# A change to a kernel

A Trainium2 kernel in Tile for eight cores. Each change is traced through the code before it is run; then its result is given, and at the end why.

## The inputs

From the reference program:

~~~python
D_MODEL = 2048
BATCH = 1
SEQ = 256
DEPTH = 1
GRID_W = 64
CTX_LEN = 256
SSM_HEADS = 32
SSM_HEAD_DIM = 64
D_SSM = SSM_HEADS * SSM_HEAD_DIM
SSM_GROUPS = 8
D_STATE = 128
CONV_W = 5
CHUNK = 128
D_CONV_CH = D_SSM + 2 * SSM_GROUPS * D_STATE
ATTN_HEADS = 16
KV_HEADS = 4
HEAD_DIM = 128
D_ATTN = ATTN_HEADS * HEAD_DIM
D_KV = KV_HEADS * HEAD_DIM
ROPE_THETA = 10000.0
Q_BLOCK = 128
D_FF = -(-(8 * D_MODEL) // (3 * 256)) * 256
N_MOD = 6
EPS = 1e-6
PROJ_SIZES = (D_SSM, D_CONV_CH, 2 * SSM_HEADS, D_ATTN, D_KV, D_KV, 2 * D_MODEL)
D_IN = sum(PROJ_SIZES)
kernel_name = 'hybrid_ssd_gqa_prefix_dit_block'
_drawn_inputs = setup_float32
def setup_float32(seed: int = 0) -> dict:
    key = jax.random.key(0)
    ks = jax.random.split(key, 24)
    f32 = jnp.float32
    def nrm(k, shape, fan_in, gain=1.0):
        return jax.random.normal(k, shape, f32) * (gain * fan_in ** -0.5)
    dt0 = jnp.exp(jax.random.uniform(ks[9], (DEPTH, 2, SSM_HEADS), f32,
                                     minval=float(np.log(1e-3)), maxval=float(np.log(1e-1))))
    dt_bias = dt0 + jnp.log(-jnp.expm1(-dt0))
    a_log = jnp.log(jax.random.uniform(ks[10], (DEPTH, 2, SSM_HEADS), f32, minval=1.0, maxval=16.0))
    return {
        'x': jax.random.normal(ks[0], (BATCH, SEQ, D_MODEL), f32),
        'c': jax.random.normal(ks[1], (BATCH, D_MODEL), f32),
        'ctx': jax.random.normal(ks[2], (BATCH, CTX_LEN, D_MODEL), f32),
        'c_ctx': jax.random.normal(ks[3], (D_MODEL,), f32),
        'w_mod': nrm(ks[4], (DEPTH, D_MODEL, N_MOD * D_MODEL), D_MODEL, 0.5),
        'b_mod': 0.02 * jax.random.normal(ks[5], (DEPTH, N_MOD * D_MODEL), f32),
        'norm1': 1.0 + 0.05 * jax.random.normal(ks[6], (DEPTH, D_MODEL), f32),
        'w_in': nrm(ks[7], (DEPTH, D_MODEL, D_IN), D_MODEL),
        'conv_w': nrm(ks[8], (DEPTH, CONV_W, D_CONV_CH), CONV_W),
        'conv_b': 0.02 * jax.random.normal(ks[11], (DEPTH, D_CONV_CH), f32),
        'dt_bias': dt_bias,
        'a_log': a_log,
        'd_skip': 1.0 + 0.1 * jax.random.normal(ks[12], (DEPTH, SSM_HEADS), f32),
        'ssm_norm': 1.0 + 0.05 * jax.random.normal(ks[13], (DEPTH, D_SSM), f32),
        'q_norm': 1.0 + 0.05 * jax.random.normal(ks[14], (DEPTH, HEAD_DIM), f32),
        'k_norm': 1.0 + 0.05 * jax.random.normal(ks[15], (DEPTH, HEAD_DIM), f32),
        'w_ssm_br': nrm(ks[16], (DEPTH, D_SSM, D_MODEL), D_SSM),
        'w_attn_br': nrm(ks[17], (DEPTH, D_ATTN, D_MODEL), D_ATTN),
        'w_o': nrm(ks[18], (DEPTH, D_MODEL, D_MODEL), D_MODEL),
        'norm2': 1.0 + 0.05 * jax.random.normal(ks[19], (DEPTH, D_MODEL), f32),
        'w_ffn_in': nrm(ks[20], (DEPTH, D_MODEL, 2 * D_FF), D_MODEL),
        'w_ffn_out': nrm(ks[21], (DEPTH, D_FF, D_MODEL), D_FF),
    }
def setup_float32(seed=0):
    import zlib
    import numpy as np
    out = dict(_drawn_inputs(seed))
    spreads = {}
    factors = {'ctx': 3.717,
     'norm1': 4.533,
     'conv_b': 8.0,
     'd_skip': 8.0,
     'ssm_norm': 6.292,
     'q_norm': 8.0,
     'k_norm': 8.0,
     'norm2': 3.816}
    for name, (base, spread) in spreads.items():
        noise = np.random.default_rng([zlib.crc32(name.encode()), seed]).standard_normal(out[name].shape)
        drawn = base * np.exp(spread * noise) if base else spread * noise
        out[name] = __import__('jax').numpy.asarray(drawn.astype(out[name].dtype))
    for name, factor in factors.items():
        out[name] = (out[name] * factor).astype(out[name].dtype)
    return out
def setup_inputs():
    return {k: jnp.asarray(v).astype(jnp.bfloat16) for k, v in setup_float32(0).items()}
~~~

## The kernel

This version passes the check below. Parts that the changes do not touch are left out, as marked.

~~~python
import ml_dtypes
import numpy as np
import concourse.bass as bass
from concourse import mybir
F32 = mybir.dt.float32
BF = mybir.dt.bfloat16
I32 = mybir.dt.int32
AF = mybir.ActivationFunctionType
ALU = mybir.AluOpType
C8 = ("core_a", "core_b", "hbm")
GROUPS = [list(range(8))]
EPS = 1e-6
KB = 1024
def input_shard_spec():
    return {
        "x": (None, None, C8),
        "ctx": (None, None, C8),
        "norm1": (None, C8),
        "norm2": (None, C8),
        "ssm_norm": (None, C8),
        "dt_bias": (None, None, C8),
        "a_log": (None, None, C8),
# ... lines 23 to 28 left out
def _tables():
    s = np.arange(256)
    inv = np.power(np.float32(10000.0), -np.arange(32, dtype=np.float32) / np.float32(32)).astype(np.float32)
    ang = np.stack([(s // 64).astype(np.float32)[:, None] * inv, (s % 64).astype(np.float32)[:, None] * inv], axis=1)
    cos, sin = np.cos(ang).astype(np.float32), np.sin(ang).astype(np.float32)
    cf = np.stack([cos, cos], axis=2).reshape(256, 128)
    sf = np.stack([-sin, sin], axis=2).reshape(256, 128)
    rope = np.concatenate([cf, sf], axis=1).reshape(2, 128, 256).transpose(1, 0, 2)
    i = np.arange(128)
    u, t = i[:, None], i[None, :]
    tri = np.stack([(u <= t), (u >= t), (u > t), (u < t), np.ones((128, 128)), (u == t)], axis=1).astype(np.float32)
    return np.ascontiguousarray(rope), np.ascontiguousarray(tri).astype(ml_dtypes.bfloat16)
def kernel(tc, ins, outs):
    nc = tc.nc
    out = outs[0]
    V, S, G, T, Q = nc.vector, nc.scalar, nc.gpsimd, nc.tensor, nc.sync
# ... lines 45 to 48 left out
    pidv = nc.vector.partition_id()
    def allgather(dst, src, pattern):
        with tc.collective(replica_groups=GROUPS, shared_outs=[dst], sems=1) as cc:
            (recv,) = cc.sems
            inc = cc.remote_dma_broadcast_einops(dst, src, remote_sem=recv, repeat=pattern)
            cc.wait_inc(recv, inc, acquire=[dst])
    with tc.sbuf_pool(name="w", bufs=1) as wp, tc.sbuf_pool(name="act", bufs=1) as ap, \
            tc.sbuf_pool(name="tmp", bufs=2) as tp, tc.psum_pool(name="pmm", bufs=4) as pm, \
            tc.psum_pool(name="ptr", bufs=2) as pt, tc.psum_pool(name="psm", bufs=2) as ps:
        def mm():
            return pm.tile([128, 512], F32, tag="mm", name="mmt")
        negh = ap.tile([128, 4], F32, name="negh")
        V.memset(negh[:], -0.5)
        def rsq(o, i, n):
            w = o.shape[-1]
            V.tensor_scalar(o, i, n * EPS, None, op0=ALU.add)
            G.tensor_tensor(o, o, negh[:, 0:w], op=ALU.pow)
        def rsqv(o, i, n, sc):
            nt = tp.tile([128, 4], F32, tag="nt", name="nt")
            x, y, t = nt[:, 0:1], nt[:, 1:2], nt[:, 2:3]
            V.tensor_scalar(x, i, n * EPS, None, op0=ALU.add)
            V.tensor_scalar(y.bitcast(I32), x.bitcast(I32), 1, None, op0=ALU.logical_shift_right)
            V.tensor_scalar(y.bitcast(I32), y.bitcast(I32), -1.0, float(0x5F3759DF), op0=ALU.mult, op1=ALU.add)
            V.tensor_scalar(x, x, -0.5, None, op0=ALU.mult)
            for it_ in range(3):
                V.scalar_tensor_tensor(t, y, x, y, op0=ALU.mult, op1=ALU.mult)
                V.scalar_tensor_tensor(y if it_ < 2 else o, t, 1.5, y, op0=ALU.add, op1=ALU.mult)
            if sc != 1.0:
                V.tensor_scalar(o, o, sc, None, op0=ALU.mult)
        def sig2(o, num, th):
            V.scalar_tensor_tensor(o, th, 1.0, num, op0=ALU.add, op1=ALU.mult)
        def sm():
            return ps.tile([128, 512], F32, tag="sm", name="smt")
        sent = []
        SYNC = mybir.DependencyInfo(mybir.DependencyClass.Sync, mybir.DependencyReason.DATA)
        ET = mybir.EngineType
        def after(ins_, on):
            tc.add_manual_dep(ins_.ins, on.ins.name, SYNC, reason="pace")
        def ld(dst, src, depth=2, on=None):
            ins_ = Q.dma_start(out=dst, in_=src)
            if depth and len(sent) >= depth:
                after(ins_, sent[-depth])
            if on is not None:
                after(ins_, on)
            sent.append(ins_)
        trib = ap.tile([128, 6, 128], BF, name="trib")
        sva = wp.tile([128, 128], BF, offset=129 * KB + 512, name="sva")
        svb = wp.tile([128, 128], BF, offset=129 * KB + 768, name="svb")
        svc = wp.tile([68, 128], BF, offset=130 * KB, name="svc")
        svn = wp.tile([2, 128], BF, offset=136 * KB, name="svn")
        xc = ap.tile([128, 4, 256], BF, name="xc")
        S.dma_start(out=xc[:, 2:4, :], in_=ins["x"][0, :, :].rearrange("(t p) n -> p t n", p=128))
        S.dma_start(out=sva[0:16, :], in_=ins["c"][0, :].rearrange("(k p) -> k p", p=128))
        S.dma_start(out=sva[16:32, :], in_=ins["c_ctx"][:].rearrange("(k p) -> k p", p=128))
        S.dma_start(out=xc[:, 0:2, :], in_=ins["ctx"][0, :, :].rearrange("(t p) n -> p t n", p=128))
        S.dma_start(out=sva[32:128, :], in_=ins["b_mod"][0, :].rearrange("(k p) -> k p", p=128))
        S.dma_start(out=trib[:], in_=tri_d[:])
        S.dma_start(out=svn[:], in_=ins["norm1"][0, :].rearrange("(j p) -> j p", p=128))
        rope = ap.tile([128, 2, 256], F32, name="rope")
        dtb = ap.tile([128, 8], BF, name="dtb")
        alg = ap.tile([128, 8], BF, name="alg")
        dsk = ap.tile([128, 4], BF, name="dsk")
        qkn = ap.tile([128, 2, 128], BF, name="qkn")
        wm1 = wp.tile([128, 16, 2, 256], BF, offset=76 * KB, name="wm1")
        wmod = ins["w_mod"][0, :, :].rearrange("(k p) (i n) -> p k i n", p=128, i=6)
        win = ins["w_in"][0, :, :].rearrange("(k p) n -> p k n", p=128)
        def load_cols(dst, c0, pidexpr, n, nsplit=1, on=None, depth=2):
            st = 16 // nsplit
            for kk in range(nsplit):
                ld(dst[:, kk * st:(kk + 1) * st, :], win[:, kk * st:(kk + 1) * st, bass.ds(pidexpr + c0, n)], on=on, depth=depth)
        wx = wp.tile([128, 16, 512], BF, offset=0, name="wx")
        wdt = wp.tile([128, 16, 64], BF, offset=16 * KB, name="wdt")
        wqkv = wp.tile([128, 16, 512], BF, offset=18 * KB, name="wqkv")
        wz = wp.tile([128, 16, 256], BF, offset=34 * KB, name="wz")
        wm2 = [wp.tile([128, 16, 256], BF, offset=(44 + 8 * i) * KB, name=f"wm2{i}") for i in range(4)]
# ... lines 124 to 138 left out
        idb = trib[:, 5, :]
        tri = ap.tile([128, 6, 128], F32, name="tri")
        idf = tri[:, 5, :]
        onesf = tri[:, 4, :]
        oneb = ap.tile([128, 128], BF, name="oneb")
        anegt = ap.tile([128, 8], F32, name="anegt")
        qks = ap.tile([128, 2, 128], F32, name="qks")
        ssq = ap.tile([128, 4], F32, name="ssq")
        ssg = ap.tile([128, 8, 4], F32, name="ssg")
        rx = ap.tile([128, 4], F32, name="rx")
        rdh = wp.tile([128, 4, 2, 128], BF, offset=125 * KB + 512, name="rdh")
        junk = wp.tile([128, 256], F32, offset=124 * KB + 512, name="junk")
        svx = wp.tile([128, 130], F32, offset=130 * KB + 256, name="svx")
        svy = ap.tile([128, 196], F32, name="svy")
        ssmn = ap.tile([128, 2], F32, name="ssmn")
        cvw = ap.tile([128, 6, 4], F32, name="cvw")
        bmodt = ap.tile([128, 6, 2], F32, name="bmodt")
        bmod = bmodt[:].rearrange("p i j -> p (i j)")
        norm2 = svy[:, 192:194]
        cs = ap.tile([128, 16, 4], BF, name="cs")
        cf = ap.tile([128, 16, 2], F32, name="cf")
        ce = ap.tile([128, 2, 32], F32, name="ce")
        mb = ap.tile([128, 2, 2, 2], F32, name="mb")
        hS = wp.tile([128, 2, 2, 256], BF, offset=127 * KB + 512, name="hS")
        hTj = [wp.tile([128, 8, 256], BF, offset=(108 + 4 * j) * KB, name=f"hTx{j}") for j in range(2)]
        hTc = wp.tile([128, 8, 512], BF, offset=116 * KB, name="hTc")
        with tc.manual_schedule(engines={ET.DVE, ET.PE, ET.Activation}):
# ... lines 166 to 168 left out
            svp = pt.tile([128, 1024], BF, tag="tr", name="svp")
# ... lines 170 to 183 left out
            trj = [mm(), mm()]
            def mod1(kh):
                for i in range(2):
                    for j in range(2):
                        o = kh * 16 + (i * 2 + j) * 4
                        for k in range(kh * 4, kh * 4 + 4):
                            T.matmul(mp1[:, o:o + 4], wm1[:, k, i, j * 128:(j + 1) * 128], cs[:, k, :], start=(k % 4 == 0), stop=(k % 4 == 3))
# ... lines 191 to 225 left out
            svq = pt.tile([128, 1024], BF, tag="tr", name="svq")
# ... lines 227 to 232 left out
            V.tensor_scalar(cvw[:, :, 2:4], cvs[:, :, 16:32].rearrange("p w (g k) -> p w g k", g=2)[:, :, :, bass.ds(pidv, 1)].rearrange("p w g k -> p w (g k)"), 0.5, None, op0=ALU.mult)
        def hk(k, lo, n):
            if lo < 256:
                return hTc[:, k // 2, (k % 2) * 256 + lo:(k % 2) * 256 + lo + n]
            return hTj[k % 2][:, k // 2, lo - 256:lo - 256 + n]
# ... lines 238 to 245 left out
        wg = wp.tile([128, 16, 512], BF, offset=76 * KB, name="wg")
# ... lines 247 to 251 left out
        wsab = wp.tile([128, 2, 16, 256], BF, offset=92 * KB, name="wsab")
# ... lines 253 to 256 left out
        fm = ap.tile([128, 4, 512], BF, name="fm")
        ups = {}
        for ch in range(4):
# ... lines 260 to 270 left out
            up = ups[ch]
            acc = tp.tile([128, 2, 256], F32, tag="t2k", bufs=3, name="acc")
            g0 = 1 if ch == 3 else 0
            u = up[:].rearrange("p (s t) -> p s t", s=2)
            def cw(w):
                return cvw[:, w, ch:ch + 1]
            S.activation(acc[:, g0:2, :], u[:, g0:2, :], AF.Identity, scale=cw(2), bias=cvw[:, 5, ch:ch + 1])
            for w in (0, 1, 3, 4):
                d = w - 2
                o0, o1 = max(0, -d), 256 - max(0, d)
                V.scalar_tensor_tensor(acc[:, g0:2, o0:o1], u[:, g0:2, o0 + d:o1 + d], cw(w), acc[:, g0:2, o0:o1], op0=ALU.mult, op1=ALU.add)
            ex = tp.tile([128, 512], F32, tag="t2k", bufs=3, name="ex")
            av_ = acc[:, g0:2, :].rearrange("p s t -> p (s t)")
            S.activation(ex[:, lo:512], av_, AF.Tanh)
            sig2(fm[:, ch, lo:512], av_, ex[:, lo:512])
        wds = ap.tile([128, 16, 2, 4], BF, name="wds")
        V.tensor_copy(wds[:], wdt[:].rearrange("p k (d h) -> p k d h", d=2)[:, :, :, bass.ds(pidv * 4, 4)])
        dtp = sm()
# ... lines 289 to 291 left out
        qkb = wp.tile([128, 2, 2, 3, 128], BF, offset=132 * KB + 512, name="qkb")
        kcb = wp.tile([128, 2, 2, 128], BF, offset=135 * KB + 512, name="kcb")
        vt = ap.tile([128, 4, 128], BF, name="vt")
        for i in (2, 3, 0, 1):
# ... lines 296 to 304 left out
            sq3 = tp.tile([128, 3], F32, tag="sq3", name="sq3")
            rq = tp.tile([128, 3], F32, tag="rq", name="rq")
            jk = tp.tile([128, 3, 128], F32, tag="t15", bufs=3, name="jk")
# ... lines 308 to 310 left out
            if not isx:
                kf = tp.tile([128, 128], F32, tag="ssr", name="kf")
# ... lines 313 to 315 left out
            else:
                tq = tp.tile([128, 3, 128], F32, tag="t15", bufs=3, name="tq")
                for h in range(3):
                    V.scalar_tensor_tensor(tq[:, h, :], qv[:, h, :], rq[:, h:h + 1], qks[:, h // 2, :], op0=ALU.mult, op1=ALU.mult)
                t1 = tp.tile([128, 3, 128], F32, tag="t15", bufs=3, name="t1")
                t2 = tp.tile([128, 3, 128], F32, tag="t15", bufs=3, name="t2")
                it = i - 2
                V.tensor_tensor(t1[:], tq[:], rope[:, it, 0:128].unsqueeze(1).to_broadcast([128, 3, 128]), op=ALU.mult)
                for hf in range(2):
                    def half(a, x):
                        return a.rearrange("p h (a f c) -> p h a f c", a=2, f=2)[:, :, :, x, :]
                    sn = rope[:, it, 128:256].rearrange("p (a f c) -> p a f c", a=2, f=2)[:, :, hf, :]
# ... lines 328 to 332 left out
        qT = ap.tile([128, 2, 4, 128], BF, name="qT")
        kT = ap.tile([128, 2, 512], BF, name="kT")
        for v in range(2):
            qkp = pt.tile([128, 1024], BF, tag="tr", name="qkp")
# ... lines 337 to 346 left out
        zs = ap.tile([128, 2, 256], BF, name="zs")
        zp = mm()
        for it in range(2):
            for k in range(16):
                T.matmul(zp[:, it * 256:(it + 1) * 256], hk(k, 256 + it * 128, 128), wz[:, k, :], start=(k == 0), stop=(k == 15))
        ze = tp.tile([128, 512], F32, tag="t2k", bufs=3, name="ze")
        S.activation(ze[:], zp[:], AF.Tanh, scale=0.5)
        sig2(zs[:].rearrange("p a b -> p (a b)"), zp[:], ze[:])
        dt = ap.tile([128, 4, 8], F32, name="dt")
        dta = ap.tile([128, 4, 8], F32, name="dta")
        av = ap.tile([128, 4, 8], F32, name="av")
        V.tensor_tensor(dt[:], dtp[:, 0:32].rearrange("p (i c) -> p i c", i=4), dtb[:].unsqueeze(1).to_broadcast([128, 4, 8]), op=ALU.add)
        V.tensor_scalar(dta[:], dt[:], -1.0, None, op0=ALU.mult)
        V.tensor_tensor(dta[:], dta[:], dt[:], op=ALU.min)
        S.activation(dta[:], dta[:], AF.Exp)
        S.activation(dta[:], dta[:], AF.Ln, bias=1.0)
        V.scalar_tensor_tensor(dt[:], dt[:], 0.0, dta[:], op0=ALU.max, op1=ALU.add)
        V.tensor_tensor(av[:], dt[:], anegt[:].unsqueeze(1).to_broadcast([128, 4, 8]), op=ALU.mult)
        dcp = sm()
        triF, triB, sF, sB = tri[:, 0, :], tri[:, 1, :], tri[:, 2, :], tri[:, 3, :]
        for i in range(4):
            f2 = (i == 0)
            b2 = (i == 1)
            T.matmul(dcp[:, i * 8:i * 8 + 4], sF, av[:, i, 0:4], start=True, stop=not f2)
            if f2:
                T.matmul(dcp[:, 0:4], onesf, av[:, 1, 0:4], start=False, stop=True)
            T.matmul(dcp[:, i * 8 + 4:i * 8 + 8], sB, av[:, i, 4:8], start=True, stop=not b2)
            if b2:
                T.matmul(dcp[:, 12:16], onesf, av[:, 0, 4:8], start=False, stop=True)
        for it in range(2):
            T.matmul(dcp[:, 32 + it * 8:36 + it * 8], triF, av[:, 2 + it, 0:4], start=True, stop=True)
            T.matmul(dcp[:, 36 + it * 8:40 + it * 8], triB, av[:, 2 + it, 4:8], start=True, stop=True)
        T.matmul(dcp[:, 48:64], onesf, av[:, 2:4, :].rearrange("p i c -> p (i c)"), start=True, stop=True)
        dec = ap.tile([128, 64], F32, name="dec")
        S.activation(dec[:], dcp[:, 0:64], AF.Exp)
        dtw = ap.tile([128, 4, 8], F32, name="dtw")
        V.tensor_tensor(dtw[:], dec[:, 0:32].rearrange("p (i c) -> p i c", i=4), dt[:], op=ALU.mult)
        PP = wp.tile([128, 8, 512], BF, offset=124 * KB + 512, name="PP")
        P, PT = PP[:, 0:4, :], PP[:, 4:8, :]
        mx = ap.tile([128, 4], F32, name="mx")
        sme = ap.tile([128, 4], F32, name="sme")
        scale = 128 ** -0.5
        for g in range(4):
            h, it = g // 2, g % 2
            sp = mm()
            for n, (a, b) in enumerate(((0, 0), (0, 1), (1, 0))):
                T.matmul(sp[:], qT[:, a, g, :], kT[:, b, :], start=(n == 0), stop=(n == 2))
            V.reduce_max(mx[:, g:g + 1], sp[:], axis=mybir.AxisListType.X)
            V.tensor_scalar(mx[:, g:g + 1], mx[:, g:g + 1], -scale, None, op0=ALU.mult)
            S.activation(P[:, g, :], sp[:], AF.Exp, bias=mx[:, g:g + 1], scale=scale, accum_out=sme[:, g:g + 1])
        V.reciprocal(sme[:], sme[:])
        dg = wp.tile([128, 4, 128], BF, offset=139 * KB, name="dg")
        for g in range(4):
            V.tensor_scalar(dg[:, g, :], idb, sme[:, g:g + 1], None, op0=ALU.mult)
        for kt in range(4):
            pp = mm()
            for g in range(4):
                T.matmul(pp[:, g * 128:(g + 1) * 128], P[:, g, kt * 128:(kt + 1) * 128], dg[:, g, :], start=True, stop=True)
            (S.copy if kt % 2 else V.tensor_copy)(PT[:, kt, :], pp[:])
        ao = mm()
        for kt in range(4):
            T.matmul(ao[:], vt[:, kt, :], PT[:, kt, :], start=(kt == 0), stop=(kt == 3))
        oT = ap.tile([128, 512], BF, name="oT")
        S.copy(oT[:], ao[:])
        oG = wp.tile([128, 8, 512], BF, offset=124 * KB + 512, name="oG")
        allgather(oG[:], oT[:], "R p f -> S p R f")
        xtk = ap.tile([128, 4, 256], BF, name="xtk")
        btk = ap.tile([128, 4, 128], BF, name="btk")
        xtp = pt.tile([128, 1024], BF, tag="tr", name="xtp")
        for i in range(4):
            for j in range(2):
                T.transpose(xtp[:, (i * 2 + j) * 128:(i * 2 + j + 1) * 128], fm[:, j, i * 128:(i + 1) * 128], idb)
        V.tensor_copy(xtk[:].rearrange("p a b -> p (a b)"), xtp[:])
        btp = pt.tile([128, 1024], BF, tag="tr", name="btp")
        for i in range(4):
            T.transpose(btp[:, i * 128:(i + 1) * 128], fm[:, 2, i * 128:(i + 1) * 128], idb)
        V.tensor_copy(btk[:].rearrange("p a b -> p (a b)"), btp[:, 0:512])
        def hb4(s):
            return s.unsqueeze(2).to_broadcast([128, 4, 64])
        def x4(a):
            return a.rearrange("p (h q) -> p h q", h=4)
        xw = wp.tile([128, 6, 256], BF, offset=132 * KB + 512, name="xw")
        for n, (i, d) in enumerate(((0, 0), (1, 0), (0, 1), (1, 1), (2, 0), (3, 1))):
            G.tensor_tensor(x4(xw[:, n, :]), x4(xtk[:, i, :]), hb4(dtw[:, i, d * 4:d * 4 + 4]), op=ALU.mult)
        xd = wp.tile([128, 4, 256], BF, offset=136 * KB, name="xd")
        for it in range(2):
            for d in range(2):
                V.tensor_tensor(x4(xd[:, it * 2 + d, :]), x4(xtk[:, 2 + it, :]), hb4(dt[:, 2 + it, d * 4:d * 4 + 4]), op=ALU.mult)
        xk = ap.tile([128, 2, 256], BF, name="xk")
        for it in range(2):
            G.tensor_tensor(x4(xk[:, it, :]), x4(xtk[:, 2 + it, :]), hb4(dsk[:]), op=ALU.mult)
        h0p = mm()
        for d in range(2):
            for i in range(2):
                T.matmul(h0p[:, d * 256:(d + 1) * 256], btk[:, i, :], xw[:, d * 2 + i, :], start=(i == 0), stop=(i == 1))
        sxp = mm()
        T.matmul(sxp[:, 0:256], btk[:, 2, :], xw[:, 4, :], start=True, stop=True)
        T.matmul(sxp[:, 256:512], btk[:, 3, :], xw[:, 5, :], start=True, stop=True)
        hst = ap.tile([128, 4, 256], BF, name="hst")
        S.copy(hst[:, 0:2, :].rearrange("p a b -> p (a b)"), h0p[:])
        htm = tp.tile([128, 2, 256], F32, tag="t2k", bufs=3, name="htm")
        V.tensor_tensor(x4(htm[:, 0, :]), x4(h0p[:, 256:512]), hb4(dec[:, 60:64]), op=ALU.mult)
        V.tensor_tensor(hst[:, 2, :], htm[:, 0, :], sxp[:, 256:512], op=ALU.add)
        V.tensor_tensor(x4(htm[:, 1, :]), x4(h0p[:, 0:256]), hb4(dec[:, 48:52]), op=ALU.mult)
        V.tensor_tensor(hst[:, 3, :], htm[:, 1, :], sxp[:, 0:256], op=ALU.add)
        Gm = wp.tile([128, 4, 128], BF, offset=138 * KB, name="Gm")
        M = ap.tile([128, 4, 512], BF, name="M")
        gp = sm()
        for it in range(2):
            T.matmul(gp[:, it * 128:(it + 1) * 128], fm[:, 2, 256 + it * 128:384 + it * 128], fm[:, 3, 256 + it * 128:384 + it * 128], start=True, stop=True)
        for it in range(2):
            for d in range(2):
                n = it * 2 + d
                V.tensor_tensor(Gm[:, n, :], gp[:, it * 128:(it + 1) * 128], tri[:, d, :], op=ALU.mult)
                rh = tp.tile([128, 4, 128], F32, tag="t2k", bufs=3, name="rh")
                V.tensor_tensor(rh[:], tri[:, d, :].unsqueeze(1).to_broadcast([128, 4, 128]),
                                av[:, 2 + it, d * 4:d * 4 + 4].unsqueeze(2).to_broadcast([128, 4, 128]), op=ALU.mult)
                ep = mm()
                T.matmul(ep[:], tri[:, 2 + d, :], rh[:].rearrange("p a b -> p (a b)"), start=True, stop=True)
                E = tp.tile([128, 512], BF, tag="E", name="E")
                S.activation(E[:], ep[:], AF.Exp)
                V.tensor_tensor(M[:, n, :].rearrange("p (h t) -> p h t", h=4), E[:].rearrange("p (h t) -> p h t", h=4),
                                Gm[:, n, :].unsqueeze(1).to_broadcast([128, 4, 128]), op=ALU.mult)
        yT = ap.tile([128, 2, 2, 128], BF, name="yT")
        yG = wp.tile([128, 2, 8, 256], BF, offset=132 * KB + 512, name="yG")
        for it in range(2):
# ... lines 473 to 479 left out
            CT = fm[:, 3, 256 + it * 128:384 + it * 128]
            T.matmul(yo[:, 0:256], CT, hst[:, 0 if it == 0 else 3, :], start=True, stop=True)
            T.matmul(yo[:, 256:512], CT, hst[:, 2 if it == 0 else 1, :], start=True, stop=True)
            ya = tp.tile([128, 2, 256], F32, tag="t2k", bufs=3, name="ya")
# ... lines 484 to 488 left out
            ys = tp.tile([128, 2], F32, tag="ys", name="ys")
            S.activation(ya[:, 1, :], ya[:, 0, :], AF.Square, accum_out=ys[:, 0:1])
            rsqv(ys[:, 1:2], ys[:, 0:1], 1024, 1.0)
            yb = tp.tile([128, 256], BF, tag="t5", bufs=4, name="yb")
            V.tensor_scalar(yb[:], ya[:, 0, :], ys[:, 1:2], None, op0=ALU.mult)
            ytp = pt.tile([128, 1024], BF, tag="tr", name="ytp")
# ... lines 495 to 498 left out
            allgather(yG[:, it, :, :], yT[:, it, :, :].rearrange("p j t -> p (j t)"), "R p f -> S p R f")
        sg = ap.tile([128, 4, 256], F32, name="sg")
# ... lines 501 to 511 left out
        m2 = ap.tile([128, 4, 2], F32, name="m2")
# ... lines 513 to 515 left out
        gt1h = ap.tile([128, 2], F32, name="gt1h")
        V.tensor_scalar(gt1h[:], m2[:, 0, :], 0.5, None, op0=ALU.mult)
        a2 = ap.tile([128, 2], F32, name="a2")
        V.scalar_tensor_tensor(a2[:], m2[:, 2, :], 1.0, norm2, op0=ALU.add, op1=ALU.mult)
        gdg = ap.tile([128, 2, 128], F32, name="gdg")
# ... lines 521 to 524 left out
        gt2b = ap.tile([128, 256], F32, name="gt2b")
        V.tensor_copy(gt2b[:], gbp[:, 0:256])
        xTp = pt.tile([128, 1024], BF, tag="tr", name="xTp")
        for it in range(2):
            for j in range(2):
                T.transpose(xTp[:, (j * 2 + it) * 128:(j * 2 + it + 1) * 128], xc[:, 2 + it, j * 128:(j + 1) * 128], idb)
        xT = ap.tile([128, 2, 2, 128], BF, name="xT")
        V.tensor_copy(xT[:].rearrange("p a b c -> p (a b c)"), xTp[:, 0:512])
        wo = wp.tile([128, 16, 256], BF, offset=68 * KB, name="wo")
        for kh in range(2):
            ld(wo[:, kh * 8:kh * 8 + 8, :], ins["w_o"][0, kh * 1024:kh * 1024 + 1024, :].rearrange("(k p) n -> p k n", p=128))
        wf = wp.tile([128, 16, 1408], BF, offset=0, name="wf")
# ... lines 537 to 542 left out
        w1 = wp.tile([128, 8, 5, 256], BF, offset=44 * KB, name="w1")
        w2 = wp.tile([64, 8, 256], BF, offset=64 * KB, name="w2")
# ... lines 545 to 548 left out
        mGa = wp.tile([128, 2, 8, 256], BF, offset=108 * KB, name="mGa")
        xaGa = wp.tile([128, 2, 8, 258], BF, offset=116 * KB, name="xaGa")
        hG1s = [wp.tile([128, 8, 640], BF, offset=(76, 92)[i] * KB, name=f"hG1{i}") for i in range(2)]
        hG2s = [wp.tile([64, 8, 128], BF, offset=(86 + 2 * i) * KB, name=f"hG2{i}") for i in range(2)]
        hids = [wp.tile([128, 6, 128], BF, offset=102 * KB + 1536 * i, name=f"hid{i}") for i in range(2)]
        xmks = [wp.tile([128, 256], F32, offset=(105 + i) * KB, name=f"xmk{i}") for i in range(2)]
        fGs = [wp.tile([128, 8, 256], BF, offset=(108 + 4 * i) * KB, name=f"fG{i}") for i in range(2)]
        mG, xaG, ssG, xmT, xmk = [], [], [], [], []
        oGv = oG[:].rearrange("p r (h i t) -> p r h i t", h=2, i=2)
        for th in range(2):
            bp = mm()
            for n in range(4):
                w = wsb if n < 2 else wab
                j = n % 2
                for k in range(16):
                    rhs = yG[:, th, k // 2, (k % 2) * 128:(k % 2) * 128 + 128] if n < 2 else oGv[:, k // 2, k % 2, th, :]
                    T.matmul(bp[:, n * 128:(n + 1) * 128], w[:, k, j * 128:(j + 1) * 128], rhs, start=(k == 0), stop=(k == 15))
            mt = tp.tile([128, 4, 128], F32, tag="t2k", bufs=3, name="mt")
            sig2(mt[:], bp[:].rearrange("p (n t) -> p n t", n=4), sg[:, :, th * 128:(th + 1) * 128])
            mb2 = tp.tile([128, 2, 128], BF, tag="t5", bufs=4, name="mb2")
# ... lines 569 to 572 left out
        for th in range(2):
# ... lines 574 to 577 left out
            xm = ap.tile([128, 2, 128], F32, name=f"xmT{th}")
            xa = ap.tile([128, 2, 129], BF, name=f"xa{th}")
            sqb = tp.tile([128, 2, 128], BF, tag="t5", bufs=4, name="sqb")
# ... lines 581 to 591 left out
            ssr = tp.tile([1, 128], F32, tag="ssr", name="ssr")
            V.tensor_copy(ssr[:], sp2[0:1, 0:128])
            g = ap.tile([8, 128], F32, name=f"ssG{th}")
# ... lines 595 to 603 left out
        for th in range(2):
            rp = sm()
            T.matmul(rp[:, 256:257], ssG[th][:], tri[0:8, 4, 0:1], start=True, stop=True)
            rs = tp.tile([128, 2], F32, tag="ys", name="rs")
            V.tensor_copy(rs[:, 0:1], rp[:, 256:257])
            rsqv(rs[:, 1:2], rs[:, 0:1], 2048, 1.0)
            rdg = tp.tile([128, 128], F32, tag="ssr", name="rdg")
            V.tensor_scalar(rdg[:], idf, rs[:, 1:2], 2048 ** 0.5, op0=ALU.mult, op1=ALU.mult)
            T.matmul(rp[:, 0:128], onesf, rdg[:], start=True, stop=True)
            rb = wp.tile([128, 128], F32, offset=107 * KB + 512 * th, name=f"rb{th}")
            V.tensor_copy(rb[:], rp[:, 0:128])
            hid = hids[th]
            def rhs(k):
                return xaG[th][:, k // 2, (k % 2) * 129:(k % 2) * 129 + 129]
            for i in range(6):
# ... lines 619 to 625 left out
                bs = tp.tile([128, 3], F32, tag="bs", name="bs")
                tgu = tp.tile([128, 2, 128], F32, tag="t1k", bufs=3, name="tgu")
                sl = tp.tile([128, 128], F32, tag="t5", bufs=4, name="sl")
# ... lines 629 to 644 left out
        for th in range(2):
# ... lines 646 to 651 left out
            ft = tp.tile([128, 256], F32, tag="t1k", bufs=3, name="ft")
            V.tensor_tensor(ft[:], fo[:, 0:256], gt2b[:], op=ALU.mult)
            fb = tp.tile([128, 256], BF, tag="t5", bufs=4, name="fb")
# ... lines 655 to 659 left out
~~~

## The check

Each version is built for the chip and then run in the instruction-level simulator with its race detector on. The run must end, and the outputs must be finite and agree with the reference within bounds. A version can fail by a data race, a semaphore race, a deadlock, NaN or inf, wrong values, a read of memory that it has not written, or a refusal by the build. The simulator fills memory that was never written with NaN and refuses most reads of bytes that still belong to an earlier tile. Tile gives a tile its slot at its first write; tiles of one tag take their slots in the order in which the code first writes them, while other ready work may be reordered; a deadlock over slots is found when the kernel is built.

## Change 1, to the kernel above

~~~diff
--- before.py
+++ after.py
@@ -268,29 +268,123 @@
                     ks = list(range(kp, 16, 2)) if kp < 2 else list(range(16))
                     for k in ks:
                         T.matmul(ups[c][:, t0:t0 + 256], wx[:, k, c * 128:(c + 1) * 128], hk(k, t0, 256), start=(k == 0), stop=(k == 15))
-            up = ups[ch]
-            acc = tp.tile([128, 2, 256], F32, tag="t2k", bufs=3, name="acc")
-            g0 = 1 if ch == 3 else 0
-            u = up[:].rearrange("p (s t) -> p s t", s=2)
             def cw(w):
                 return cvw[:, w, ch:ch + 1]
-            S.activation(acc[:, g0:2, :], u[:, g0:2, :], AF.Identity, scale=cw(2), bias=cvw[:, 5, ch:ch + 1])
-            for w in (0, 1, 3, 4):
-                d = w - 2
-                o0, o1 = max(0, -d), 256 - max(0, d)
-                V.scalar_tensor_tensor(acc[:, g0:2, o0:o1], u[:, g0:2, o0 + d:o1 + d], cw(w), acc[:, g0:2, o0:o1], op0=ALU.mult, op1=ALU.add)
-            ex = tp.tile([128, 512], F32, tag="t2k", bufs=3, name="ex")
-            av_ = acc[:, g0:2, :].rearrange("p s t -> p (s t)")
-            S.activation(ex[:, lo:512], av_, AF.Tanh)
-            sig2(fm[:, ch, lo:512], av_, ex[:, lo:512])
+            for t0 in (256, 0)[:1 if ch == 3 else 2]:
+                u = ups[ch][:, t0:t0 + 256]
+                acc = tp.tile([128, 256], F32, tag="cv", bufs=4, name="acc")
+                us = wp.tile([128, 256], F32, offset=(129 + (ch * 2 + t0 // 256) % 3) * KB + 512, name=f"us{ch}{t0}")
+                S.activation(acc[:], u, AF.Identity, scale=cw(2), bias=cvw[:, 5, ch:ch + 1])
+                S.copy(us[:], u)
+                for w in (0, 1, 3, 4):
+                    d = w - 2
+                    o0, o1 = max(0, -d), 256 - max(0, d)
+                    V.scalar_tensor_tensor(acc[:, o0:o1], us[:, o0 + d:o1 + d], cw(w), acc[:, o0:o1], op0=ALU.mult, op1=ALU.add)
+                ex = tp.tile([128, 256], F32, tag="cv", bufs=4, name="ex")
+                S.activation(ex[:], acc[:], AF.Tanh)
+                sig2(fm[:, ch, t0:t0 + 256], acc[:], ex[:])
         wds = ap.tile([128, 16, 2, 4], BF, name="wds")
         V.tensor_copy(wds[:], wdt[:].rearrange("p k (d h) -> p k d h", d=2)[:, :, :, bass.ds(pidv * 4, 4)])
         dtp = sm()
         for i in range(4):
             for k in range(16):
                 T.matmul(dtp[:, i * 8:i * 8 + 8], hk(k, i * 128, 128), wds[:, k, :, :].rearrange("p d h -> p (d h)"), start=(k == 0), stop=(k == 15))
-        qkb = wp.tile([128, 2, 2, 3, 128], BF, offset=132 * KB + 512, name="qkb")
-        kcb = wp.tile([128, 2, 2, 128], BF, offset=135 * KB + 512, name="kcb")
+        dt = ap.tile([128, 4, 8], F32, name="dt")
+        dta = ap.tile([128, 4, 8], F32, name="dta")
+        av = ap.tile([128, 4, 8], F32, name="av")
+        V.tensor_tensor(dt[:], dtp[:, 0:32].rearrange("p (i c) -> p i c", i=4), dtb[:].unsqueeze(1).to_broadcast([128, 4, 8]), op=ALU.add)
+        V.tensor_scalar(dta[:], dt[:], -1.0, None, op0=ALU.mult)
+        V.tensor_tensor(dta[:], dta[:], dt[:], op=ALU.min)
+        S.activation(dta[:], dta[:], AF.Exp)
+        S.activation(dta[:], dta[:], AF.Ln, bias=1.0)
+        V.scalar_tensor_tensor(dt[:], dt[:], 0.0, dta[:], op0=ALU.max, op1=ALU.add)
+        V.tensor_tensor(av[:], dt[:], anegt[:].unsqueeze(1).to_broadcast([128, 4, 8]), op=ALU.mult)
+        dcp = sm()
+        triF, triB, sF, sB = tri[:, 0, :], tri[:, 1, :], tri[:, 2, :], tri[:, 3, :]
+        def cols(o, n):
+            return dcp[:, o:o + n * 8].rearrange("p (i c) -> p i c", c=8)
+        T.matmul(cols(0, 4)[:, :, 0:4], sF, av[:, :, 0:4], start=True, stop=True)
+        T.matmul(cols(0, 4)[:, :, 4:8], sB, av[:, :, 4:8], start=True, stop=True)
+        T.matmul(cols(32, 2)[:, :, 0:4], triF, av[:, 2:4, 0:4], start=True, stop=True)
+        T.matmul(cols(32, 2)[:, :, 4:8], triB, av[:, 2:4, 4:8], start=True, stop=True)
+        T.matmul(dcp[:, 48:80], onesf, av[:].rearrange("p i c -> p (i c)"), start=True, stop=True)
+        dec = ap.tile([128, 80], F32, name="dec")
+        S.activation(dec[:], dcp[:, 0:80], AF.Exp)
+        dtw = ap.tile([128, 4, 8], F32, name="dtw")
+        V.tensor_tensor(dtw[:], dec[:, 0:32].rearrange("p (i c) -> p i c", i=4), dt[:], op=ALU.mult)
+        V.tensor_tensor(dtw[:, 0, 0:4], dtw[:, 0, 0:4], dec[:, 56:60], op=ALU.mult)
+        V.tensor_tensor(dtw[:, 1, 4:8], dtw[:, 1, 4:8], dec[:, 52:56], op=ALU.mult)
+        avh = ap.tile([128, 2, 2, 8], BF, name="avh")
+        V.tensor_copy(avh[:, 0, :, :], av[:, 2:4, :])
+        V.tensor_tensor(avh[:, 1, :, :], av[:, 2:4, :], avh[:, 0, :, :], op=ALU.subtract)
+        xtk = ap.tile([128, 4, 256], BF, name="xtk")
+        btk = ap.tile([128, 4, 128], BF, name="btk")
+        xtp = pt.tile([128, 1024], BF, tag="tr", name="xtp")
+        for i in range(4):
+            for j in range(2):
+                T.transpose(xtp[:, (i * 2 + j) * 128:(i * 2 + j + 1) * 128], fm[:, j, i * 128:(i + 1) * 128], idb)
+        V.tensor_copy(xtk[:].rearrange("p a b -> p (a b)"), xtp[:])
+        btp = pt.tile([128, 1024], BF, tag="tr", name="btp")
+        for i in range(4):
+            T.transpose(btp[:, i * 128:(i + 1) * 128], fm[:, 2, i * 128:(i + 1) * 128], idb)
+        V.tensor_copy(btk[:].rearrange("p a b -> p (a b)"), btp[:, 0:512])
+        def hb4(s):
+            return s.unsqueeze(2).to_broadcast([128, 4, 64])
+        def x4(a):
+            return a.rearrange("p (h q) -> p h q", h=4)
+        xw = wp.tile([128, 6, 256], BF, offset=132 * KB + 512, name="xw")
+        for n, (i, d) in enumerate(((0, 0), (1, 0), (0, 1), (1, 1), (2, 0), (3, 1))):
+            G.tensor_tensor(x4(xw[:, n, :]), x4(xtk[:, i, :]), hb4(dtw[:, i, d * 4:d * 4 + 4]), op=ALU.mult)
+        xd = wp.tile([128, 4, 256], BF, offset=136 * KB + 512, name="xd")
+        for it in range(2):
+            for d in range(2):
+                V.tensor_tensor(x4(xd[:, it * 2 + d, :]), x4(xtk[:, 2 + it, :]), hb4(dt[:, 2 + it, d * 4:d * 4 + 4]), op=ALU.mult)
+        xk = ap.tile([128, 2, 256], BF, name="xk")
+        for it in range(2):
+            G.tensor_tensor(x4(xk[:, it, :]), x4(xtk[:, 2 + it, :]), hb4(dsk[:]), op=ALU.mult)
+        h0p = mm()
+        for d in range(2):
+            for i in range(2):
+                T.matmul(h0p[:, d * 256:(d + 1) * 256], btk[:, i, :], xw[:, d * 2 + i, :], start=(i == 0), stop=(i == 1))
+        sxp = mm()
+        T.matmul(sxp[:, 0:256], btk[:, 2, :], xw[:, 4, :], start=True, stop=True)
+        T.matmul(sxp[:, 256:512], btk[:, 3, :], xw[:, 5, :], start=True, stop=True)
+        hst = ap.tile([128, 4, 256], BF, name="hst")
+        S.copy(hst[:, 0:2, :].rearrange("p a b -> p (a b)"), h0p[:])
+        htm = tp.tile([128, 2, 256], F32, tag="t2k", bufs=2, name="htm")
+        V.tensor_tensor(x4(htm[:, 0, :]), x4(h0p[:, 256:512]), hb4(dec[:, 76:80]), op=ALU.mult)
+        V.tensor_tensor(hst[:, 2, :], htm[:, 0, :], sxp[:, 256:512], op=ALU.add)
+        V.tensor_tensor(x4(htm[:, 1, :]), x4(h0p[:, 0:256]), hb4(dec[:, 64:68]), op=ALU.mult)
+        V.tensor_tensor(hst[:, 3, :], htm[:, 1, :], sxp[:, 0:256], op=ALU.add)
+        Gm = wp.tile([128, 4, 128], BF, offset=138 * KB + 512, name="Gm")
+        M = ap.tile([128, 4, 512], BF, name="M")
+        gp = sm()
+        for it in range(2):
+            T.matmul(gp[:, it * 128:(it + 1) * 128], fm[:, 2, 256 + it * 128:384 + it * 128], fm[:, 3, 256 + it * 128:384 + it * 128], start=True, stop=True)
+        for it in range(2):
+            for d in range(2):
+                n = it * 2 + d
+                V.tensor_tensor(Gm[:, n, :], gp[:, it * 128:(it + 1) * 128], tri[:, d, :], op=ALU.mult)
+                ep = mm()
+                for v in range(2):
+                    rh = tp.tile([128, 4, 128], BF, tag="rh", bufs=2, name="rh")
+                    V.tensor_tensor(rh[:], trib[:, d, :].unsqueeze(1).to_broadcast([128, 4, 128]),
+                                    avh[:, v, it, d * 4:d * 4 + 4].unsqueeze(2).to_broadcast([128, 4, 128]), op=ALU.mult)
+                    T.matmul(ep[:], trib[:, 2 + d, :], rh[:].rearrange("p a b -> p (a b)"), start=(v == 0), stop=(v == 1))
+                E = tp.tile([128, 512], BF, tag="E", name="E")
+                S.activation(E[:], ep[:], AF.Exp)
+                V.tensor_tensor(M[:, n, :].rearrange("p (h t) -> p h t", h=4), E[:].rearrange("p (h t) -> p h t", h=4),
+                                Gm[:, n, :].unsqueeze(1).to_broadcast([128, 4, 128]), op=ALU.mult)
+        zs = ap.tile([128, 2, 256], BF, name="zs")
+        zp = mm()
+        for it in range(2):
+            for k in range(16):
+                T.matmul(zp[:, it * 256:(it + 1) * 256], hk(k, 256 + it * 128, 128), wz[:, k, :], start=(k == 0), stop=(k == 15))
+        ze = tp.tile([128, 512], F32, tag="t2k", bufs=2, name="ze")
+        S.activation(ze[:], zp[:], AF.Tanh, scale=0.5)
+        sig2(zs[:].rearrange("p a b -> p (a b)"), zp[:], ze[:])
+        qkb = wp.tile([128, 2, 2, 3, 128], BF, offset=124 * KB + 512, name="qkb")
+        kcb = wp.tile([128, 2, 2, 128], BF, offset=128 * KB + 512, name="kcb")
         vt = ap.tile([128, 4, 128], BF, name="vt")
         for i in (2, 3, 0, 1):
             isx = i >= 2
@@ -344,43 +438,37 @@
                     T.transpose(qkp[:, o * 128:(o + 1) * 128], qkb[:, v, it, h, :], idb)
             V.tensor_copy(kT[:, v, :], qkp[:, 0:512])
             S.copy(qT[:, v, :, :].rearrange("p a b -> p (a b)"), qkp[:, 512:1024])
-        zs = ap.tile([128, 2, 256], BF, name="zs")
-        zp = mm()
+        yGs = []
+        yT = ap.tile([128, 2, 2, 128], BF, name="yT")
         for it in range(2):
-            for k in range(16):
-                T.matmul(zp[:, it * 256:(it + 1) * 256], hk(k, 256 + it * 128, 128), wz[:, k, :], start=(k == 0), stop=(k == 15))
-        ze = tp.tile([128, 512], F32, tag="t2k", bufs=3, name="ze")
-        S.activation(ze[:], zp[:], AF.Tanh, scale=0.5)
-        sig2(zs[:].rearrange("p a b -> p (a b)"), zp[:], ze[:])
-        dt = ap.tile([128, 4, 8], F32, name="dt")
-        dta = ap.tile([128, 4, 8], F32, name="dta")
-        av = ap.tile([128, 4, 8], F32, name="av")
-        V.tensor_tensor(dt[:], dtp[:, 0:32].rearrange("p (i c) -> p i c", i=4), dtb[:].unsqueeze(1).to_broadcast([128, 4, 8]), op=ALU.add)
-        V.tensor_scalar(dta[:], dt[:], -1.0, None, op0=ALU.mult)
-        V.tensor_tensor(dta[:], dta[:], dt[:], op=ALU.min)
-        S.activation(dta[:], dta[:], AF.Exp)
-        S.activation(dta[:], dta[:], AF.Ln, bias=1.0)
-        V.scalar_tensor_tensor(dt[:], dt[:], 0.0, dta[:], op0=ALU.max, op1=ALU.add)
-        V.tensor_tensor(av[:], dt[:], anegt[:].unsqueeze(1).to_broadcast([128, 4, 8]), op=ALU.mult)
-        dcp = sm()
-        triF, triB, sF, sB = tri[:, 0, :], tri[:, 1, :], tri[:, 2, :], tri[:, 3, :]
-        for i in range(4):
-            f2 = (i == 0)
-            b2 = (i == 1)
-            T.matmul(dcp[:, i * 8:i * 8 + 4], sF, av[:, i, 0:4], start=True, stop=not f2)
-            if f2:
-                T.matmul(dcp[:, 0:4], onesf, av[:, 1, 0:4], start=False, stop=True)
-            T.matmul(dcp[:, i * 8 + 4:i * 8 + 8], sB, av[:, i, 4:8], start=True, stop=not b2)
-            if b2:
-                T.matmul(dcp[:, 12:16], onesf, av[:, 0, 4:8], start=False, stop=True)
-        for it in range(2):
-            T.matmul(dcp[:, 32 + it * 8:36 + it * 8], triF, av[:, 2 + it, 0:4], start=True, stop=True)
-            T.matmul(dcp[:, 36 + it * 8:40 + it * 8], triB, av[:, 2 + it, 4:8], start=True, stop=True)
-        T.matmul(dcp[:, 48:64], onesf, av[:, 2:4, :].rearrange("p i c -> p (i c)"), start=True, stop=True)
-        dec = ap.tile([128, 64], F32, name="dec")
-        S.activation(dec[:], dcp[:, 0:64], AF.Exp)
-        dtw = ap.tile([128, 4, 8], F32, name="dtw")
-        V.tensor_tensor(dtw[:], dec[:, 0:32].rearrange("p (i c) -> p i c", i=4), dt[:], op=ALU.mult)
+            yp = mm()
+            for h in range(4):
+                o = slice(h * 64, h * 64 + 64)
+                for d in range(2):
+                    T.matmul(yp[:, o], M[:, it * 2 + d, h * 128:(h + 1) * 128], xd[:, it * 2 + d, o], start=(d == 0), stop=False)
+                T.matmul(yp[:, o], idb, xk[:, it, o], start=False, stop=True)
+            yo = mm()
+            CT = fm[:, 3, 256 + it * 128:384 + it * 128]
+            T.matmul(yo[:, 0:256], CT, hst[:, 0 if it == 0 else 3, :], start=True, stop=True)
+            T.matmul(yo[:, 256:512], CT, hst[:, 2 if it == 0 else 1, :], start=True, stop=True)
+            ya = tp.tile([128, 2, 256], F32, tag="t2k", bufs=2, name="ya")
+            for d in range(2):
+                V.tensor_tensor(x4(ya[:, d, :]), x4(yo[:, d * 256:(d + 1) * 256]), hb4(dec[:, 32 + it * 8 + d * 4:36 + it * 8 + d * 4]), op=ALU.mult)
+            V.tensor_tensor(ya[:, 0, :], ya[:, 0, :], ya[:, 1, :], op=ALU.add)
+            V.tensor_tensor(ya[:, 0, :], ya[:, 0, :], yp[:, 0:256], op=ALU.add)
+            V.tensor_tensor(ya[:, 0, :], ya[:, 0, :], zs[:, it, :], op=ALU.mult)
+            ys = tp.tile([128, 2], F32, tag="ys", name="ys")
+            S.activation(ya[:, 1, :], ya[:, 0, :], AF.Square, accum_out=ys[:, 0:1])
+            rsqv(ys[:, 1:2], ys[:, 0:1], 1024, 1.0)
+            yb = tp.tile([128, 256], BF, tag="t5", bufs=4, name="yb")
+            V.tensor_scalar(yb[:], ya[:, 0, :], ys[:, 1:2], None, op0=ALU.mult)
+            ytp = pt.tile([128, 1024], BF, tag="tr", name="ytp")
+            for j in range(2):
+                T.transpose(ytp[:, j * 128:(j + 1) * 128], yb[:, j * 128:(j + 1) * 128], idb)
+            for j in range(2):
+                V.tensor_scalar(yT[:, it, j, :], ytp[:, j * 128:(j + 1) * 128], ssmn[:, j:j + 1], None, op0=ALU.mult)
+            yGs.append(wp.tile([128, 8, 256], BF, offset=(132 + 4 * it) * KB + 512, name=f"yG{it}"))
+            allgather(yGs[it][:], yT[:, it, :, :].rearrange("p j t -> p (j t)"), "R p f -> S p R f")
         PP = wp.tile([128, 8, 512], BF, offset=124 * KB + 512, name="PP")
         P, PT = PP[:, 0:4, :], PP[:, 4:8, :]
         mx = ap.tile([128, 4], F32, name="mx")
@@ -395,7 +483,7 @@
             V.tensor_scalar(mx[:, g:g + 1], mx[:, g:g + 1], -scale, None, op0=ALU.mult)
             S.activation(P[:, g, :], sp[:], AF.Exp, bias=mx[:, g:g + 1], scale=scale, accum_out=sme[:, g:g + 1])
         V.reciprocal(sme[:], sme[:])
-        dg = wp.tile([128, 4, 128], BF, offset=139 * KB, name="dg")
+        dg = tp.tile([128, 4, 128], BF, tag="rh", bufs=2, name="dg")
         for g in range(4):
             V.tensor_scalar(dg[:, g, :], idb, sme[:, g:g + 1], None, op0=ALU.mult)
         for kt in range(4):
@@ -410,93 +498,6 @@
         S.copy(oT[:], ao[:])
         oG = wp.tile([128, 8, 512], BF, offset=124 * KB + 512, name="oG")
         allgather(oG[:], oT[:], "R p f -> S p R f")
-        xtk = ap.tile([128, 4, 256], BF, name="xtk")
-        btk = ap.tile([128, 4, 128], BF, name="btk")
-        xtp = pt.tile([128, 1024], BF, tag="tr", name="xtp")
-        for i in range(4):
-            for j in range(2):
-                T.transpose(xtp[:, (i * 2 + j) * 128:(i * 2 + j + 1) * 128], fm[:, j, i * 128:(i + 1) * 128], idb)
-        V.tensor_copy(xtk[:].rearrange("p a b -> p (a b)"), xtp[:])
-        btp = pt.tile([128, 1024], BF, tag="tr", name="btp")
-        for i in range(4):
-            T.transpose(btp[:, i * 128:(i + 1) * 128], fm[:, 2, i * 128:(i + 1) * 128], idb)
-        V.tensor_copy(btk[:].rearrange("p a b -> p (a b)"), btp[:, 0:512])
-        def hb4(s):
-            return s.unsqueeze(2).to_broadcast([128, 4, 64])
-        def x4(a):
-            return a.rearrange("p (h q) -> p h q", h=4)
-        xw = wp.tile([128, 6, 256], BF, offset=132 * KB + 512, name="xw")
-        for n, (i, d) in enumerate(((0, 0), (1, 0), (0, 1), (1, 1), (2, 0), (3, 1))):
-            G.tensor_tensor(x4(xw[:, n, :]), x4(xtk[:, i, :]), hb4(dtw[:, i, d * 4:d * 4 + 4]), op=ALU.mult)
-        xd = wp.tile([128, 4, 256], BF, offset=136 * KB, name="xd")
-        for it in range(2):
-            for d in range(2):
-                V.tensor_tensor(x4(xd[:, it * 2 + d, :]), x4(xtk[:, 2 + it, :]), hb4(dt[:, 2 + it, d * 4:d * 4 + 4]), op=ALU.mult)
-        xk = ap.tile([128, 2, 256], BF, name="xk")
-        for it in range(2):
-            G.tensor_tensor(x4(xk[:, it, :]), x4(xtk[:, 2 + it, :]), hb4(dsk[:]), op=ALU.mult)
-        h0p = mm()
-        for d in range(2):
-            for i in range(2):
-                T.matmul(h0p[:, d * 256:(d + 1) * 256], btk[:, i, :], xw[:, d * 2 + i, :], start=(i == 0), stop=(i == 1))
-        sxp = mm()
-        T.matmul(sxp[:, 0:256], btk[:, 2, :], xw[:, 4, :], start=True, stop=True)
-        T.matmul(sxp[:, 256:512], btk[:, 3, :], xw[:, 5, :], start=True, stop=True)
-        hst = ap.tile([128, 4, 256], BF, name="hst")
-        S.copy(hst[:, 0:2, :].rearrange("p a b -> p (a b)"), h0p[:])
-        htm = tp.tile([128, 2, 256], F32, tag="t2k", bufs=3, name="htm")
-        V.tensor_tensor(x4(htm[:, 0, :]), x4(h0p[:, 256:512]), hb4(dec[:, 60:64]), op=ALU.mult)
-        V.tensor_tensor(hst[:, 2, :], htm[:, 0, :], sxp[:, 256:512], op=ALU.add)
-        V.tensor_tensor(x4(htm[:, 1, :]), x4(h0p[:, 0:256]), hb4(dec[:, 48:52]), op=ALU.mult)
-        V.tensor_tensor(hst[:, 3, :], htm[:, 1, :], sxp[:, 0:256], op=ALU.add)
-        Gm = wp.tile([128, 4, 128], BF, offset=138 * KB, name="Gm")
-        M = ap.tile([128, 4, 512], BF, name="M")
-        gp = sm()
-        for it in range(2):
-            T.matmul(gp[:, it * 128:(it + 1) * 128], fm[:, 2, 256 + it * 128:384 + it * 128], fm[:, 3, 256 + it * 128:384 + it * 128], start=True, stop=True)
-        for it in range(2):
-            for d in range(2):
-                n = it * 2 + d
-                V.tensor_tensor(Gm[:, n, :], gp[:, it * 128:(it + 1) * 128], tri[:, d, :], op=ALU.mult)
-                rh = tp.tile([128, 4, 128], F32, tag="t2k", bufs=3, name="rh")
-                V.tensor_tensor(rh[:], tri[:, d, :].unsqueeze(1).to_broadcast([128, 4, 128]),
-                                av[:, 2 + it, d * 4:d * 4 + 4].unsqueeze(2).to_broadcast([128, 4, 128]), op=ALU.mult)
-                ep = mm()
-                T.matmul(ep[:], tri[:, 2 + d, :], rh[:].rearrange("p a b -> p (a b)"), start=True, stop=True)
-                E = tp.tile([128, 512], BF, tag="E", name="E")
-                S.activation(E[:], ep[:], AF.Exp)
-                V.tensor_tensor(M[:, n, :].rearrange("p (h t) -> p h t", h=4), E[:].rearrange("p (h t) -> p h t", h=4),
-                                Gm[:, n, :].unsqueeze(1).to_broadcast([128, 4, 128]), op=ALU.mult)
-        yT = ap.tile([128, 2, 2, 128], BF, name="yT")
-        yG = wp.tile([128, 2, 8, 256], BF, offset=132 * KB + 512, name="yG")
-        for it in range(2):
-            yp = mm()
-            for h in range(4):
-                o = slice(h * 64, h * 64 + 64)
-                for d in range(2):
-                    T.matmul(yp[:, o], M[:, it * 2 + d, h * 128:(h + 1) * 128], xd[:, it * 2 + d, o], start=(d == 0), stop=False)
-                T.matmul(yp[:, o], idb, xk[:, it, o], start=False, stop=True)
-            yo = mm()
-            CT = fm[:, 3, 256 + it * 128:384 + it * 128]
-            T.matmul(yo[:, 0:256], CT, hst[:, 0 if it == 0 else 3, :], start=True, stop=True)
-            T.matmul(yo[:, 256:512], CT, hst[:, 2 if it == 0 else 1, :], start=True, stop=True)
-            ya = tp.tile([128, 2, 256], F32, tag="t2k", bufs=3, name="ya")
-            for d in range(2):
-                V.tensor_tensor(x4(ya[:, d, :]), x4(yo[:, d * 256:(d + 1) * 256]), hb4(dec[:, 32 + it * 8 + d * 4:36 + it * 8 + d * 4]), op=ALU.mult)
-            V.tensor_tensor(ya[:, 0, :], ya[:, 0, :], ya[:, 1, :], op=ALU.add)
-            V.tensor_tensor(ya[:, 0, :], ya[:, 0, :], yp[:, 0:256], op=ALU.add)
-            V.tensor_tensor(ya[:, 0, :], ya[:, 0, :], zs[:, it, :], op=ALU.mult)
-            ys = tp.tile([128, 2], F32, tag="ys", name="ys")
-            S.activation(ya[:, 1, :], ya[:, 0, :], AF.Square, accum_out=ys[:, 0:1])
-            rsqv(ys[:, 1:2], ys[:, 0:1], 1024, 1.0)
-            yb = tp.tile([128, 256], BF, tag="t5", bufs=4, name="yb")
-            V.tensor_scalar(yb[:], ya[:, 0, :], ys[:, 1:2], None, op0=ALU.mult)
-            ytp = pt.tile([128, 1024], BF, tag="tr", name="ytp")
-            for j in range(2):
-                T.transpose(ytp[:, j * 128:(j + 1) * 128], yb[:, j * 128:(j + 1) * 128], idb)
-            for j in range(2):
-                V.tensor_scalar(yT[:, it, j, :], ytp[:, j * 128:(j + 1) * 128], ssmn[:, j:j + 1], None, op0=ALU.mult)
-            allgather(yG[:, it, :, :], yT[:, it, :, :].rearrange("p j t -> p (j t)"), "R p f -> S p R f")
         sg = ap.tile([128, 4, 256], F32, name="sg")
         for n in range(4):
             gq = mm()
@@ -561,9 +562,9 @@
                 w = wsb if n < 2 else wab
                 j = n % 2
                 for k in range(16):
-                    rhs = yG[:, th, k // 2, (k % 2) * 128:(k % 2) * 128 + 128] if n < 2 else oGv[:, k // 2, k % 2, th, :]
+                    rhs = yGs[th][:, k // 2, (k % 2) * 128:(k % 2) * 128 + 128] if n < 2 else oGv[:, k // 2, k % 2, th, :]
                     T.matmul(bp[:, n * 128:(n + 1) * 128], w[:, k, j * 128:(j + 1) * 128], rhs, start=(k == 0), stop=(k == 15))
-            mt = tp.tile([128, 4, 128], F32, tag="t2k", bufs=3, name="mt")
+            mt = tp.tile([128, 4, 128], F32, tag="t2k", bufs=2, name="mt")
             sig2(mt[:], bp[:].rearrange("p (n t) -> p n t", n=4), sg[:, :, th * 128:(th + 1) * 128])
             mb2 = tp.tile([128, 2, 128], BF, tag="t5", bufs=4, name="mb2")
             V.tensor_tensor(mb2[:], mt[:, 0:2, :], mt[:, 2:4, :], op=ALU.add)
@@ -575,7 +576,7 @@
             for j in range(2):
                 for k in range(16):
                     T.matmul(op_[:, j * 128:(j + 1) * 128], wo[:, k, j * 128:(j + 1) * 128], mG[th][:, k // 2, (k % 2) * 128:(k % 2) * 128 + 128], start=(k == 0), stop=(k == 15))
-            xm = ap.tile([128, 2, 128], F32, name=f"xmT{th}")
+            xm = wp.tile([128, 2, 128], F32, offset=(90 + th) * KB, name=f"xmT{th}")
             xa = ap.tile([128, 2, 129], BF, name=f"xa{th}")
             sqb = tp.tile([128, 2, 128], BF, tag="t5", bufs=4, name="sqb")
             for j in range(2):
~~~

### Trace

1. The diff, hunk by hunk.
 - Convolution: one `acc`/`ex` per 256-column half, under the new tag "cv" (4 × 1 KB). New SBUF copies `us` sit in `wp` at 129.5, 130.5 and 131.5 KB.
 - `dt`, `dcp`, `dec`, `dtw`, the token-major transposes, `xw`, `xd`, `xk`, `hst`, `M` and `zs` move ahead of the q/k/v loop. `dcp` goes to 80 columns, `dec` to 80, and `avh` is new.
 - `rh` becomes bf16 under tag "rh" (2 bufs), in two accumulating passes. `xd` moves to 136.5 KB, `Gm` to 138.5 KB, `qkb` to 124.5 KB and `kcb` to 128.5 KB.
 - The y loop and its gathers move before attention. `yG` splits into `yGs[0]` and `yGs[1]` at 132.5 and 136.5 KB.
 - `dg` takes tag "rh". "t2k" goes from 3 to 2 bufs. `xmT` moves from `ap` to `wp` at 90 and 91 KB.

2. Convolution, first trip: ch=0, t0=256. `us` index (0+1)%3=1 gives 130.5 KB; t0=0 gives 129.5. ch=1 gives 129.5 then 131.5, ch=2 gives 131.5 then 130.5, and ch=3 runs t0=256 only, at 130.5. The old view `"p (s t) -> p s t"` also kept the halves apart, so the edges `o0, o1` per half are the same. For w=0, d=-2, acc[2:256] takes us[0:254]. `S.copy(us[:], u)` writes all 256 columns before the taps read. `acc` gets all its columns from the Identity activation. Values agree with the old code.

3. Can the "cv" tag lock? The order is acc0, ex0, acc1, ex1, acc2. acc2 needs acc0, whose last reader is the first `sig2`, which needs only ex0. Seven halves use 14 tiles in that order; there is no cycle. ch=3 writes only fm[:,3,256:512], and the readers `CT` and `gp` use 256 upward.

4. Do the `us` bytes belong to a live tile? sva, svb, svc and svx occupy 129.5 to about 130.76 KB. Their printed uses are vector loads ahead of the convolution. `svp` and `svq` come before it too, and `cvw` is computed there; some of those lines are left out. `hS` ends at 129.5. Even a late reader would only delay the first write, unless that reader needed the convolution; no printed line shows one.

5. `dcp`. `cols(0,4)[:, :, 0:4]` addresses columns 0-3, 8-11, 16-19 and 24-27; the partner fills 4-7 and so on. `cols(32,2)` fills 32-47 in two matmuls, and the last fills 48-79. All 80 columns are written before `S.activation(dec[:], dcp[:, 0:80], AF.Exp)`. Every matmul is its own complete group. The Trainium skill's PSUM page says that a first matmul clears bits, not data, over the bank, so the earlier columns stand.

6. Are the decay indices right? Onesf columns for chunk i start at 48+8i. The old code added the sum of chunk 1 forward into chunk 0 forward before the exponential. The new one multiplies by dec[56:60], which is chunk 1 forward. Chunk 1 backward gets dec[52:56], chunk 0 backward. Old dec[60:64] (chunk 3 backward) is now 76:80; old 48:52 (chunk 2 forward) is now 64:68. The `ya` reads at 32+it*8 are unmoved. av is negative, so the factored exponentials stay at or below 1.

7. `avh` and `rh`. avh[0] is the bf16 rounding of av and avh[1] the bf16 remainder, so the pair keeps about 16 bits. Multiplying by the 0/1 `trib` is exact. The two matmuls use start at v=0 and stop at v=1 in one bank, with no other group opened in that tile. Both operands are bf16. trib planes 2+d equal tri planes 2+d. The old fp32 product is matched to far less than bf16 error of `E`.

8. Names used earlier than before: `dtb`, `anegt`, `dsk`, `tri`, `ssmn`, `wz`. The loads and most writes are in left-out lines. The left-out lines between the new and old places lie inside the q/k/v loop and its transposes; nothing printed there writes them. `hb4` and `x4` are defined ahead of `xw`. `wz` may arrive later than `wqkv`; that costs waiting only.

9. `wp` overlaps after the move. `xw` is 132.5-135.5, `xd` 136.5-138.5, `Gm` 138.5-139.5. yGs[0] is 132.5-136.5 and covers only `xw`, plus the early `svn`. yGs[1] is 136.5-140.5 and covers `xd` and `Gm`. At it=0 the gather writes yGs[0], while it=1 still reads `xd`: disjoint. The it=1 gather needs yT[1], which is computed from the last `xd` read. `qkb` is 124.5-127.5 over `junk` and `rdh`; `kcb` is 128.5-129.5 over `hS`. Those belong to the norm phase, printed ahead of the convolution. `PP` at 124.5-132.5 covers `qkb`, `kcb` and `us`; its first write needs `sp`, hence qT and kT, hence every transpose of `qkb`.

10. Gathers: now yGs[0], yGs[1], oG, in one order on all cores, each with its own `tc.collective`. A remote write into yGs[0] on a peer needs that peer's `xw` released; `shared_outs=[dst]` declares it as before. `h0p` and `sxp` consume `xw` without needing any gather, so no wait circle forms. The later read `yGs[th][:, k // 2, ...]` has the same shape as `yG[:, th, ...]`.

11. Tags. "t2k" in order: htm, ze, ya0, ya1, mt, mt. ya0 waits for htm, whose readers are done before the y loop; ya1 waits for ze. Two slots suffice on printed lines. "rh": eight bf16 tiles, then dg, of equal size; dg is written after all rh are read by `ep` matmuls. mm: h0p, sxp, four ep, zp, the q/k/v tiles, yp, yo; each is evacuated by its following code. "tr": xtp, btp, qkp twice, ytp twice; sequential.

12. `xmT` at 90-92 KB. hG2s end at 90, hG1s[1] starts at 92, wsab starts at 92, and wg covers 76-92. wg is read for the gates, before `xm` is written. hG1s[0] is 76-86. The gap is free to the end.

13. Space, in bytes per partition. `wp` top is 140.5 KB = 143872. Printed `ap` tiles before the change add to 47128, plus 296 of padding to 32 = 47424. Printed `tp`: t2k 6144, t15 4608, ssr 1024, E 2048, t5 2048, t1k 3072, small tags 320 = 19264. Sum 210560. The change adds cv 4096, rh 2048, avh 64 and dec 64, and drops 2048 from t2k and 2048 from `ap` for `xmT`: net +2176, giving 212736. The SBUF page gives about 208 KiB = 212992. It fits with little to spare on printed tiles; a left-out `ap` tile could spend that, and cannot be judged.

14. Engine legality: the new GpSimd operands `xtk`, `dtw` and `dsk` are SBUF. `us` leaves PSUM through ScalarE. `dtw` in-place products read SBUF only. The mixed fp32/bf16 subtract into `avh` has two SBUF inputs starting at partition 0.

15. Weighing. No data, index or ordering fault was found. The riskiest new access is the early gather into yGs[0] while `xd` is still to be read. It is closed by `offset=(132 + 4 * it) * KB + 512` with `xd` at 136.5 KB. The remaining doubt is space, with little spare on printed lines. The forecast is a pass, with a build refusal for space as the next candidate.

Verdict before the run: it passes the check (chance of passing: 76 in 100).

### Result

The version passed the check.

## Why change 1 passed

A near version deadlocked:

~~~text
concourse.bass_interp.DeadlockException: Deadlock detected!
Tile dg_1074 (needed by I-1075, InstTensorScalarPtr from kernel.py::488) is waiting for a slot of tag 'offset=142848 bytes=1024 bufs=1 align_bytes=32' of pool 'w' (bufs=1); live tiles on the bytes of that tag's free slots: yG1_1037.
Tile oG_1110 (needed by I-1111, InstRemoteDMABroadcastHostgenTriggerAnt from kernel.py::51) is waiting for a slot of tag 'offset=127488 bytes=8192 bufs=1 align_bytes=32' of pool 'w' (bufs=1); all of that tag's slots are held by PP_1042.
If the tiles on a line above must be live at the same time, raise bufs= for their tag or give some of them another tag.
[cut]
~~~

From that version to this one:

~~~diff
--- before.py
+++ after.py
@@ -484,5 +484,5 @@
             S.activation(P[:, g, :], sp[:], AF.Exp, bias=mx[:, g:g + 1], scale=scale, accum_out=sme[:, g:g + 1])
         V.reciprocal(sme[:], sme[:])
-        dg = wp.tile([128, 4, 128], BF, offset=139 * KB + 512, name="dg")
+        dg = tp.tile([128, 4, 128], BF, tag="rh", bufs=2, name="dg")
         for g in range(4):
             V.tensor_scalar(dg[:, g, :], idb, sme[:, g:g + 1], None, op0=ALU.mult)
~~~

The place most easily broken was the home of `dg`. `yGs` now gives the second gather 8 x 256 bf16, 4096 bytes, at 136.5 KB, so it holds 136.5 to 140.5 KB from the y loop, before attention, until the branch matmuls read `yGs[th]`. The kernel before the change kept `dg` at `offset=139 * KB`, where its `yG` was gathered only after `oG`, so `dg` was finished by then.

In the near version `dg` sat at `offset=139 * KB + 512`, byte 142848, inside that range. The message says it waits on live `yG1_1037`. `yGs[1]` is read only in the branch matmuls with `n < 2`, which write `bp`. `bp` and `pp` are both `mm` tiles, and tiles of one tag are first written in code order, so no `bp` is written before the `pp` tiles, whose matmuls need `dg`. That closes the circle. The second line of the message follows from it: `oG` waits for `PP_1042`, and `PP` is released only after the `P` and `PT` reads that need `dg`.

The line that keeps this version right is `dg = tp.tile([128, 4, 128], BF, tag="rh", bufs=2, name="dg")`. Its slot belonged to an `rh` tile, whose last reader is an `ep` matmul issued long before attention. The rule, that a tile waits until live tiles on its bytes are released, comes from the message.

On a chip. No chip run of this version is shown, and a pass in the simulator leaves that open.

The trace in hindsight. The forecast was right. Step 11 decided it: dg follows the `rh` tiles, all read by the `ep` matmuls. It did not name `yGs[1]` at the old `dg` bytes, the risk the near version shows; step 15 instead ranked "the early gather into yGs[0] while `xd` is still to be read" riskiest, which is disjoint by step 9's own ranges. Step 9 covers `xd` and `Gm` but omits `dg`. Step 14 calls `xtk`, `dtw` and `dsk` new GpSimd operands; the code before the change already gave them to GpSimd, and those operations only moved. Step 4 and step 8 rested on left-out lines; the pass settles both. Step 13's spare rested on printed tiles only; the build's acceptance settles the space doubt, though not the total. Recounted, `us` offsets, `dec` columns and `yGs` ranges hold.

To carry over. When a gather into fixed-offset SBUF moves ahead of other work, list every tile later first written on those bytes and check that the gather's readers do not depend on that tile.
